# A change to a kernel

A Trainium2 kernel in Tile. Each change is traced through the code before it is run; then its result is given, and at the end why.

## The inputs

From the reference program:

~~~python
D_MODEL = 1024
BATCH = 1
SEQ = 2048
DEPTH = 2
GRID_W = 64
CTX_LEN = 256
D_MIX = D_MODEL
W_F = D_MIX // 4
W_ATT = D_MIX // 4
W_CONV = D_MIX // 4
W_POOL = D_MIX // 4
HEAD_DIM = 64
N_HEADS = W_ATT // HEAD_DIM
N_KV_HEADS = N_HEADS // 2
GQA = N_HEADS // N_KV_HEADS
KV_DIM = N_KV_HEADS * HEAD_DIM
ATT_SCALE = HEAD_DIM ** -0.5
ROPE_FREQS = HEAD_DIM // 4
ROPE_THETA = 10000.0
Q_BLOCK = 128
F_HEADS = 4
F_DIM = W_F // F_HEADS
CONV_W = 3
POOL_WINDOWS = (2, 4, 8, 16)
POOL_DIM = W_POOL // len(POOL_WINDOWS)
EPS = 1e-6
SPLIT_WIDTHS = (W_ATT, KV_DIM, KV_DIM, W_ATT, W_F, W_F, W_CONV, W_CONV, W_CONV, W_CONV, W_POOL, W_POOL)
D_IN = sum(SPLIT_WIDTHS)
kernel_name = "hymba_style_parallel_hybrid_dit"
_drawn_inputs = setup_inputs
def setup_inputs(seed: int = 0) -> dict:
    key = jax.random.key(seed)
    ks = jax.random.split(key, 20)
    f32 = jnp.float32
    nrm = lambda k, shape: jax.random.normal(k, shape, f32)
    return {
        "x": nrm(ks[0], (BATCH, SEQ, D_MODEL)),
        "c": nrm(ks[1], (BATCH, D_MODEL)),
        "ctx": nrm(ks[2], (BATCH, CTX_LEN, D_MODEL)),
        "c_ctx": nrm(ks[3], (D_MODEL,)),
        "w_mod": nrm(ks[4], (DEPTH, D_MODEL, 3 * D_MODEL)) * (0.5 * D_MODEL ** -0.5),
        "b_mod": nrm(ks[5], (DEPTH, 3 * D_MODEL)) * 0.02,
        "norm_g": 1.0 + 0.05 * nrm(ks[6], (DEPTH, D_MODEL)),
        "w_in": nrm(ks[7], (DEPTH, D_MODEL, D_IN)) * D_MODEL ** -0.5,
        "q_gain": 1.0 + 0.05 * nrm(ks[8], (DEPTH, HEAD_DIM)),
        "k_gain": 1.0 + 0.05 * nrm(ks[9], (DEPTH, HEAD_DIM)),
        "w_fourier": nrm(ks[10], (DEPTH, W_F, W_F)) * W_F ** -0.5,
        "conv_w": nrm(ks[11], (DEPTH, CONV_W, W_CONV)) * CONV_W ** -0.5,
        "conv_b": nrm(ks[12], (DEPTH, W_CONV)) * 0.02,
        "pool_w": nrm(ks[13], (DEPTH, len(POOL_WINDOWS), POOL_DIM, POOL_DIM)) * POOL_DIM ** -0.5,
        "pool_scale": 1.0 + 0.1 * nrm(ks[14], (DEPTH, W_POOL)),
        "w_out": nrm(ks[15], (DEPTH, D_MIX, D_MODEL)) * D_MIX ** -0.5,
    }
def setup_inputs(seed=0):
    import zlib
    import numpy as np
    out = dict(_drawn_inputs(seed))
    spreads = {}
    factors = {'ctx': 8.0,
     'c_ctx': 8.0,
     'b_mod': 2.788,
     'q_gain': 8.0,
     'k_gain': 8.0,
     'conv_b': 8.0,
     'pool_scale': 4.677}
    for name, (base, spread) in spreads.items():
        noise = np.random.default_rng([zlib.crc32(name.encode()), seed]).standard_normal(out[name].shape)
        drawn = base * np.exp(spread * noise) if base else spread * noise
        out[name] = __import__('jax').numpy.asarray(drawn.astype(out[name].dtype))
    for name, factor in factors.items():
        out[name] = (out[name] * factor).astype(out[name].dtype)
    return out
~~~

## The kernel

This version passes the check below. Parts that the changes do not touch are left out, as marked.

~~~python
import math
from contextlib import ExitStack
import numpy as np
import concourse.bass as bass
import concourse.tile as tile
from concourse import bass_isa, mybir
from concourse._compat import with_exitstack
F32 = mybir.dt.float32
F32R = mybir.dt.float32r
F16 = mybir.dt.float16
BF16 = mybir.dt.bfloat16
ACTF = mybir.ActivationFunctionType
# ... lines 13 to 16 left out
DEPTH = 2
D = 1024
KC = 8
NCTX = 256
SEQ = 2048
G = NCTX + SEQ
EPS = 1e-6
BLK = [(0, 256)] + [(256 + 512 * i, 512) for i in range(4)]
# ... lines 25 to 28 left out
R_C, R_L, L_ROWS = 0, 16, 42
R_G, R_BM, R_CW, R_CB, R_PS = 0, 8, 32, 38, 40
QW = 194
LOGIT = 4096.0
PSHIFT = 13.0 * math.log(2.0)
MROW = 2.0 ** 15
TINY = 1e-30
@with_exitstack
def hybrid_kernel(ctx: ExitStack, tc: tile.TileContext, T, out):
    nc = tc.nc
    PE, ACT, DVE, POOL, SP = nc.tensor, nc.scalar, nc.vector, nc.gpsimd, nc.sync
    def pool(name, bufs=1, **kw):
        return ctx.enter_context(tc.tile_pool(name=name, bufs=bufs, **kw))
    const = pool("const")
    slot = pool("slot", 26)
# ... lines 44 to 50 stand in the diff
        def bank(dt=F32):
            i[0] += 1
            tag = tags[i[0] % len(tags)]
            return banks[tag].tile([128, 2048 // mybir.dt.size(dt)], dt, tag=tag, name=tag)
        return bank
    st_bank, mx_bank, pv_bank, fl_bank = (ring(t) for t in ("st", "mx", "pv", "fl"))
    tok_bank, aux_bank, gate_bank = ring("st", "pv"), ring("mx", "fl"), ring("st", "fl")
    def big(shape, dt, name):
        return slot.tile(shape, dt, tag="s", name=name)
    def wst(shape, dt, name):
        return wst_p.tile(shape, dt, tag="wst", name=name)
    mixd = tc.dram_tile([8, 128, G], F32, name="mixd")
    zd = tc.dram_tile([8, 128, G], F32, name="zd")
    qd = tc.dram_tile([18, 128, 4, 192], F16, name="qd")
# ... lines 65 to 71 stand in the diff
    vrow = big([nvec, 128], F32, "vrow")
    SP.dma_start(out=vrow, in_=T["vecs"])
    id16 = const.tile([128, 128], F16, name="id16")
    DVE.tensor_copy(out=id16, in_=id32)
    nh = const.tile([128, 8], F32, name="nh")
    POOL.memset(nh, -0.5)
    ones = const.tile([128, 128], F32, name="ones")
    POOL.memset(ones, 1.0)
    vec = const.tile([128, nvec], F32, name="vec")
    pst = st_bank()
    PE.transpose(out=pst[:, 0:nvec], in_=vrow, identity=id32[0:nvec, 0:nvec])
    DVE.tensor_copy(out=vec, in_=pst[:, 0:nvec])
    sc32 = const.tile([128, KC, 2], F32, name="sc32")
    ACT.activation(out=sc32.rearrange("p k s -> p s k"), in_=vec[:, 0:16].rearrange("p (s k) -> p s k", s=2), func=ACTF.Silu)
    sc = const.tile([128, KC, 4], F32R, name="sc")
    ACT.copy(out=sc[:, :, 0:2], in_=sc32)
    DVE.tensor_tensor(out=sc[:, :, 2:4], in0=sc32, in1=sc[:, :, 0:2].bitcast(F32), op=ALU.subtract)
    gain = const.tile([128, DEPTH, 4, 64], F32, name="gain")
# ... lines 90 to 92 left out
    def col(L, r, n=1):
        o = R_L + L * L_ROWS + r
        return vec[:, o:o + n]
    def absmax(src, name="am"):
        mx = sm.tile([128, 1], F32, tag="mx", name="mx")
        DVE.tensor_reduce(out=mx, in_=src, axis=AX.X, op=ALU.max, apply_absolute_value=True)
        am = sm.tile([128, 1], F32, tag="am", name=name)
        POOL.partition_all_reduce(am, mx, 128, RED.absmax)
        return am
    def scales(am, top, tag):
        inv = sm.tile([128, 1], F32, tag=tag + "i", name=tag + "i")
        DVE.tensor_scalar(out=inv, in0=am, scalar1=TINY, scalar2=1.0 / top, op0=ALU.max, op1=ALU.mult)
        s = sm.tile([128, 1], F32, tag=tag + "s", name=tag + "s")
        DVE.reciprocal(s, inv)
        return s, inv
    def split_scaled(src, s, hi, lo):
        ACT.activation(out=hi, in_=src, func=ACTF.Copy, scale=s)
        DVE.scalar_tensor_tensor(out=lo, in0=src, scalar=s, in1=hi, op0=ALU.mult, op1=ALU.subtract)
    modT = {}
    def modulate(L, c, bank, tp, wide=256):
# ... lines 113 to 118 stand in the diff
            for j in range(2):
                k = 2 * i + j
                for f in range(0, 512, wide):
                    a = slice(f, f + wide)
                    hi = tp.tile([128, wide], F32R, tag="hi", name="wmh")
# ... lines 124 to 132 stand in the diff
        for j in range(4):
            PE.transpose(out=pt[:, j, :], in_=row[:, j * 128:(j + 1) * 128], identity=id32[0:4, 0:4])
        m = modT[L][:, 4 * c:4 * c + 4, :]
        DVE.tensor_tensor(out=m, in0=pt[:, :, 0:2], in1=col(L, R_BM + 4 * c, 4).unsqueeze(2).to_broadcast([128, 4, 2]), op=ALU.add)
        DVE.tensor_tensor(out=m, in0=pt[:, :, 2:4], in1=m, op=ALU.add)
    aff = {}
    def affine(L):
        m = modT[L]
        ab = mod_p.tile([128, 2, KC, 2], F32, tag="ab", name="ab")
        t = sm.tile([128, KC, 2], F32, tag="abt", name="abt")
        DVE.scalar_tensor_tensor(out=ab[:, 0], in0=m[:, 8:16, :], scalar=1.0,
                                 in1=col(L, R_G, 8).unsqueeze(2).to_broadcast([128, KC, 2]), op0=ALU.add, op1=ALU.mult)
        u = sm.tile([128, KC, 2], F32, tag="abu", name="abu")
        DVE.scalar_tensor_tensor(out=t, in0=ab[:, 0], scalar=-1.0, in1=ab[:, 0], op0=ALU.mult, op1=ALU.max)
        DVE.scalar_tensor_tensor(out=u, in0=m[:, 0:8, :], scalar=-1.0, in1=m[:, 0:8, :], op0=ALU.mult, op1=ALU.max)
        DVE.scalar_tensor_tensor(out=t, in0=t, scalar=32.0, in1=u, op0=ALU.mult, op1=ALU.add)
        am = absmax(t.rearrange("p k s -> p (k s)"))
        inv = mod_p.tile([128, 1], F32, tag="invh", name="invh")
        DVE.tensor_scalar(out=inv, in0=am, scalar1=TINY, scalar2=2.0 ** -14, op0=ALU.max, op1=ALU.mult)
        s = sm.tile([128, 1], F32, tag="sh", name="sh")
        DVE.reciprocal(s, inv)
        DVE.tensor_scalar(out=ab[:, 0], in0=ab[:, 0], scalar1=s, scalar2=None, op0=ALU.mult)
        DVE.tensor_scalar(out=ab[:, 1], in0=m[:, 0:8, :], scalar1=s, scalar2=None, op0=ALU.mult)
        aff[L] = (ab, inv)
    hT = {}
    def alloc_h(b):
        n = BLK[b][1]
        per = 2048 // n
        hT[b] = [[big([128, per, n], F16, f"h{b}{part}{i}") for i in range(KC // per)] for part in range(2)]
    def h_ap(b, part, k, t0, n, nk=1):
        per = 2048 // BLK[b][1]
        t = hT[b][part][k // per]
        return t[:, k % per, t0:t0 + n] if nk == 1 else t[:, k % per:k % per + nk, t0:t0 + n]
    def rms_scale(ss, n, count, tag):
        ms = sm.tile([128, 8], F32, tag=tag, name=tag)[:, 0:n]
        POOL.tensor_scalar(out=ms, in0=ss, scalar1=1.0 / count, scalar2=EPS, op0=ALU.mult, op1=ALU.add)
        POOL.tensor_tensor(out=ms, in0=ms, in1=nh[:, 0:n], op=ALU.pow)
        return ms
    def prep_tile(L, b, t, xt, tmp, psum):
        ab, _ = aff[L]
        s = 1 if b == 0 else 0
        xn = tmp.tile([128, D], F32, tag="xn", name="xn")
# ... lines 175 to 184 stand in the diff
                k = 4 * half + j
                PE.transpose(out=pt[:, j * 128:(j + 1) * 128], in_=xn[:, k * 128:(k + 1) * 128], identity=id32)
            h32 = tmp.tile([128, 4, 128], F32, tag="h32", name="h32")
            for j in range(4):
                k = 4 * half + j
                DVE.tensor_scalar(out=h32[:, j, :], in0=pt[:, j * 128:(j + 1) * 128], scalar1=ab[:, 0, k, s:s + 1],
                                  scalar2=ab[:, 1, k, s:s + 1], op0=ALU.mult, op1=ALU.add)
            hi = h_ap(b, 0, 4 * half, t * 128, 128, 4)
            ACT.copy(out=hi, in_=h32)
            POOL.tensor_tensor(out=h_ap(b, 1, 4 * half, t * 128, 128, 4), in0=h32, in1=hi, op=ALU.subtract)
    def load_w(L, g):
        st = wst([128, 1024], F32, "wst")
        SP.dma_start(out=st, in_=T["w_in"][L, g])
        am = absmax(st)
        s, m = scales(am, 2.0 ** 14, "w")
        w = wsp_p.tile([128, 2, KC, 128], F16, tag="w", name="w")
        split_scaled(st, s, w[:, 0].rearrange("p k f -> p (k f)"), w[:, 1].rearrange("p k f -> p (k f)"))
        inv = wsp_p.tile([128, 1], F32, tag="winv", name="winv")
        DVE.tensor_tensor(out=inv, in0=m, in1=aff[L][1], op=ALU.mult)
        return w, inv
    PASSES = ((0, 0), (1, 0), (0, 1))
    def feat_major(w, b, bank):
        n = BLK[b][1]
        ps = bank()[:, 0:n]
        for k in range(KC):
            for i, (wp, hp) in enumerate(PASSES):
                PE.matmul(out=ps, lhsT=w[:, wp, k, :], rhs=h_ap(b, hp, k, 0, n),
                          start=(k == 0 and i == 0), stop=(k == KC - 1 and i == 2))
            if k % 2:
                yield n
        return ps
    def tok_major(w, b):
        nt = BLK[b][1] // 128
        ps = tok_bank()[:, 0:nt * 128].rearrange("p (t f) -> p t f", f=128)
        for t in range(nt):
            for k in range(KC):
                for i, (wp, hp) in enumerate(PASSES):
                    PE.matmul(out=ps[:, t, :], lhsT=h_ap(b, hp, k, t * 128, 128), rhs=w[:, wp, k, :],
                              start=(k == 0 and i == 0), stop=(k == KC - 1 and i == 2))
# ... lines 224 to 227 left out
        DVE.tensor_reduce(out=stat[L][0][:, c:c + 1], in_=o, axis=AX.X, op=ALU.max, apply_absolute_value=True)
# ... lines 229 to 231 left out
    def token_groups(L, tp):
        mxs = mod_p.tile([128, 80], F32, tag="mxs", name="mxs")
        POOL.memset(mxs, 0.0)
        zms = mod_p.tile([128, 16], F32, tag="zms", name="zms")
        POOL.memset(zms, 0.0)
        vms = mod_p.tile([128, 8], F32, tag="vms", name="vms")
        POOL.memset(vms, 0.0)
# ... lines 239 to 241 left out
        def fourier_in(j, w, b):
            g0, n = BLK[b]
            ps = tok_major(w[0], b)
            u = buf("u")[:, 0:n].rearrange("p (t f) -> p t f", f=128)
            ACT.activation(out=u, in_=ps, func=ACTF.Copy, scale=w[1])
            SP.dma_start(out=ud[j, g0 // 128:(g0 + n) // 128].rearrange("t p f -> p t f"), in_=u)
        def values(w, b):
            g0, n = BLK[b]
            ps = tok_major(w[0], b)
            v = buf("vr")[:, 0:n]
            ACT.activation(out=v.rearrange("p (t f) -> p t f", f=128), in_=ps, func=ACTF.Copy, scale=w[1])
            DVE.tensor_reduce(out=vms[:, b:b + 1], in_=v, axis=AX.X, op=ALU.max, apply_absolute_value=True)
            SP.dma_start(out=vd[g0 // 128:(g0 + n) // 128].rearrange("t p f -> p t f"), in_=v.rearrange("p (t f) -> p t f", f=128))
        gm = sm.tile([128, 1], F32, tag="gm", name="gm")
        DVE.tensor_reduce(out=gm, in_=gain[:, L, 0, :], axis=AX.X, op=ALU.max, apply_absolute_value=True)
        gi = sm.tile([128, 1], F32, tag="gi", name="gi")
        DVE.tensor_scalar(out=gi, in0=gm, scalar1=TINY, scalar2=8.0 / 2.0 ** 14, op0=ALU.max, op1=ALU.mult)
        gs = sm.tile([128, 1], F32, tag="gs", name="gs")
        DVE.reciprocal(gs, gi)
        gk = sm.tile([128, 1], F32, tag="gk", name="gk")
        DVE.tensor_scalar(out=gk, in0=gm, scalar1=TINY, scalar2=LOGIT / 2.0 ** 14, op0=ALU.max, op1=ALU.mult)
        gq = tp.tile([128, 4, 64], F32, tag="gq", name="gq")
        DVE.tensor_scalar(out=gq[:, 0:2], in0=gain[:, L, 0:2], scalar1=gs, scalar2=None, op0=ALU.mult)
        DVE.tensor_scalar(out=gq[:, 2:4], in0=gain[:, L, 2:4], scalar1=gk, scalar2=None, op0=ALU.mult)
        def rope_table(b, key):
            i = 2 if key else 0
            if b == 0:
                return gq[:, i].unsqueeze(1).to_broadcast([128, 2, 64]), None
            tb = tp.tile([128, 2, 4, 64], F32, tag="rope", name="rope")
            t0 = (BLK[b][0] - NCTX) // 128
            SP.dma_start(out=tb, in_=T["k_rope"][:, :, t0:t0 + 4, :])
            for a in range(2):
                POOL.tensor_tensor(out=tb[:, a], in0=tb[:, a], in1=gq[:, i + a].unsqueeze(1).to_broadcast([128, 4, 64]), op=ALU.mult)
            return tb[:, 0], tb[:, 1]
        def heads(g, w, b, table):
            g0, n = BLK[b]
# ... lines 278 to 281 left out
            ACT.activation(out=sq.rearrange("p (t f) -> p t f", f=128), in_=ps, func=ACTF.Square, scale=w[1])
            ss = sm.tile([128, 8], F32, tag="ssq", name="ssq")[:, 0:2 * nt]
# ... lines 284 to 318 left out
        def block(b):
            on = b in layer_blocks(L)
            if on:
                for j in range(2):
                    fourier_in(j, wu[j], b)
            heads(K0, wk, b, rope_table(b, True))
            values(wv, b)
            if on:
                table = rope_table(b, False)
                for j in range(2):
                    heads(Q0 + j, wq[j], b, table)
        return block
    def gate_groups(L, tp):
        for row, g in enumerate((ZF, ZF + 1, ZA, ZA + 1, ZC, ZC + 1, ZP, ZP + 1)):
            wz, iz = load_w(L, g)
            for b in layer_blocks(L):
                g0, n = BLK[b]
                ps = yield from feat_major(wz, b, gate_bank)
                z = tp.tile([128, 512], F32, tag="z", name="z")[:, 0:n]
                ACT.activation(out=z, in_=ps, func=ACTF.Silu, scale=iz)
                if row in (Z_A, Z_A + 1):
                    c = stat[L][3]
                    DVE.tensor_reduce(out=stat[L][2][:, c:c + 1], in_=z, axis=AX.X, op=ALU.max, apply_absolute_value=True)
                    stat[L][3] += 1
                SP.dma_start(out=zd[row, :, g0:g0 + n], in_=z)
    def local_groups(L, tp):
        blocks = layer_blocks(L)
# ... lines 346 to 349 left out
        def halo(t, prev, b, w):
# ... lines 351 to 357 left out
            if last and w == 16:
                POOL.memset(t[:, 16 + n:24 + n], 0.0)
        for j in range(2):
# ... lines 361 to 364 left out
            for b in blocks:
                g0, n = BLK[b]
                first, last = ends(b)
                pt, pb = tb, bb
                lo = 0 if first else -8
                hi = n if last else n - 8
                w = hi - lo
                z = ebuf("zc")[:, 0:w]
                SP.dma_start(out=z, in_=zd[Z_C + j, :, g0 + lo:g0 + hi])
                ps = yield from feat_major(wc, b, fl_bank)
                c_sb = ebuf("c_sb")
                ACT.activation(out=c_sb[:, 0:n], in_=ps, func=ACTF.Copy, scale=ic)
                ps = yield from feat_major(wh, b, fl_bank)
# ... lines 378 to 380 left out
                ps = yield from feat_major(wb, b, fl_bank)
                bb = ebuf("bb")
                ACT.activation(out=bb[:, 8:8 + n], in_=ps, func=ACTF.Copy, scale=ib)
                halo(bb, pb, b, 8)
                y = ebuf("y")[:, 0:w]
                c0 = 16 + lo
                POOL.tensor_scalar(out=y, in0=tb[:, c0:c0 + w], scalar1=col(L, R_CW + 2 + j), scalar2=col(L, R_CB + j),
                                   op0=ALU.mult, op1=ALU.add)
                DVE.scalar_tensor_tensor(out=y, in0=tb[:, c0 - 1:c0 - 1 + w], scalar=col(L, R_CW + j), in1=y, op0=ALU.mult, op1=ALU.add)
                DVE.scalar_tensor_tensor(out=y, in0=tb[:, c0 + 1:c0 + 1 + w], scalar=col(L, R_CW + 4 + j), in1=y, op0=ALU.mult, op1=ALU.add)
                POOL.tensor_tensor(out=y, in0=y, in1=bb[:, 8 + lo:8 + hi], op=ALU.mult)
                POOL.tensor_tensor(out=y, in0=y, in1=z, op=ALU.mult)
                track(L, y)
                SP.dma_start(out=mixd[MO_C + j, :, g0 + lo:g0 + hi], in_=y)
        for j in range(2):
            wu, iu = load_w(L, UP + j)
            pw32 = tp.tile([128, 128], F32, tag="pw32", name="pw32")
            POOL.memset(pw32, 0.0)
            for i in range(2):
                SP.dma_start(out=pw32[64 * i:64 * i + 64, 64 * i:64 * i + 64], in_=T["pool_w"][L, 2 * j + i])
            pw = tp.tile([128, 2, 128], F32R, tag="pw", name="pw")
            ACT.copy(out=pw[:, 0], in_=pw32)
            DVE.tensor_tensor(out=pw[:, 1], in0=pw32, in1=pw[:, 0].bitcast(F32), op=ALU.subtract)
            ub = None
            for b in blocks:
                g0, n = BLK[b]
                first, last = ends(b)
                pu = ub
                lo = 0 if first else -8
                hi = n if last else n - 8
                w = hi - lo
                z = ebuf("zp")[:, 0:w]
                SP.dma_start(out=z, in_=zd[Z_P + j, :, g0 + lo:g0 + hi])
                ps = yield from feat_major(wu, b, fl_bank)
                ub = ebuf("ub")
                ACT.activation(out=ub[:, 16:16 + n], in_=ps, func=ACTF.Copy, scale=iu)
                halo(ub, pu, b, 16)
                c0, c1 = 16 + lo, 16 + hi
                W = ebuf("W")
                def add(o, src, d, a, e, p0=0, p1=128):
                    POOL.tensor_tensor(out=o[p0:p1, a:e], in0=src[p0:p1, a - d[0]:e - d[0]], in1=src[p0:p1, a + d[1]:e + d[1]], op=ALU.add)
                A = ebuf("A")
                if j == 0:
                    add(W, ub, (1, 0), c0, c1, 0, 64)
                    add(A, ub, (1, 0), c0 - 1, c1 + 1, 64, 128)
                    add(W, A, (1, 1), c0, c1, 64, 128)
                else:
                    add(A, ub, (1, 0), c0 - 7, c1 + 7)
                    B = ebuf("B")
                    add(B, A, (1, 1), c0 - 6, c1 + 6)
                    add(W, B, (2, 2), c0, c1, 0, 64)
                    add(A, B, (2, 2), c0 - 4, c1 + 4, 64, 128)
                    add(W, A, (4, 4), c0, c1, 64, 128)
                if first:
                    POOL.tensor_tensor(out=W[:, c0:c0 + 8], in0=W[:, c0:c0 + 8], in1=edge[:, j, 0:8], op=ALU.mult)
                if last:
                    POOL.tensor_tensor(out=W[:, c1 - 8:c1], in0=W[:, c1 - 8:c1], in1=edge[:, j, 8:16], op=ALU.mult)
                DVE.scalar_tensor_tensor(out=W[:, c0:c1], in0=W[:, c0:c1], scalar=invw[:, j:j + 1], in1=ub[:, c0:c1], op0=ALU.mult, op1=ALU.subtract)
                dh = tp.tile([128, 520], F32R, tag="dh", name="dh")
                dl = tp.tile([128, 520], F32R, tag="dl", name="dl")
                ACT.copy(out=dh[:, 0:w], in_=W[:, c0:c1])
                DVE.tensor_tensor(out=dl[:, 0:w], in0=W[:, c0:c1], in1=dh[:, 0:w].bitcast(F32), op=ALU.subtract)
                o = ebuf("o")[:, 0:w]
                for a, e in ((0, min(w, 512)), (512, w)):
                    if e <= a:
                        continue
                    ps = fl_bank()[:, 0:e - a]
                    PE.matmul(out=ps, lhsT=pw[:, 0], rhs=dh[:, a:e], start=True, stop=False)
                    PE.matmul(out=ps, lhsT=pw[:, 1], rhs=dh[:, a:e], start=False, stop=False)
                    PE.matmul(out=ps, lhsT=pw[:, 0], rhs=dl[:, a:e], start=False, stop=True)
                    DVE.scalar_tensor_tensor(out=o[:, a:e], in0=ps, scalar=col(L, R_PS + j), in1=z[:, a:e], op0=ALU.mult, op1=ALU.mult)
                track(L, o)
                SP.dma_start(out=mixd[MO_P + j, :, g0 + lo:g0 + hi], in_=o)
    def split_r(dst, src, act_in=None):
        ACT.copy(out=dst[0], in_=src)
        DVE.tensor_tensor(out=dst[1], in0=src, in1=dst[0].bitcast(F32), op=ALU.subtract)
# ... lines 457 to 463 stand in the diff
        for cs in range(2):
            for j in range(2):
                ps = mx_bank()[:, 0:256]
                PE.matmul(out=ps, lhsT=cd[:, cs, :], rhs=wf[:, j, :], start=True, stop=True)
                split_r((wms[0][:, cs, j, :], wms[1][:, cs, j, :]), ps)
        def dft(dst, terms, n):
            ps = mx_bank()[:, 0:256]
            k = 0
            for data, table in terms:
                for dp, tp_ in ((0, 0), (0, 1), (1, 0)):
                    PE.matmul(out=ps, lhsT=data[:, dp, :], rhs=table[:, tp_, :], start=(k == 0), stop=(k == 3 * len(terms) - 1))
                    k += 1
            split_r(dst, ps)
        c = math.cos(math.pi / 4)
        c1, c3 = math.cos(math.pi / 8), math.cos(3 * math.pi / 8)
        pq = {}
        for j in range(2):
            us = [ub([128, 8, 128], F32, f"u{j}{i}") for i in range(2)]
            for i in range(2):
                SP.dma_start(out=us[i], in_=ud[j, 2 + 8 * i:10 + 8 * i].rearrange("t p f -> p t f"))
            oo = ub([128, 8, 128], F32, "oo")
            cd_ = ub([128, 8, 128], F32, "cd_")
            tmp = ub([128, 8, 128], F32, "ftmp")
# ... lines 487 to 491 left out
            AD, SU = ALU.add, ALU.subtract
            tt(oo[:, 1:8], us[0][:, 1:8], us[1][:, 7:0:-1], SU)
            tt(ee[:, 1:8], us[0][:, 1:8], us[1][:, 7:0:-1], AD, POOL)
            tt(oo[:, 0], us[0][:, 0], us[1][:, 0], SU)
            tt(ee[:, 0], us[0][:, 0], us[1][:, 0], AD, POOL)
            tt(ab_[:, 1:4], ee[:, 1:4], ee[:, 7:4:-1], AD, POOL)
            tt(ab_[:, 4:7], ee[:, 1:4], ee[:, 7:4:-1], SU)
            tt(cd_[:, 1:4], oo[:, 1:4], oo[:, 7:4:-1], SU, POOL)
# ... lines 500 to 507 left out
            def piece(name):
                return tp.tile([128, 128], F32, tag="t32", name=name)
            def emit(k):
                dtab = tp.tile([128, 384], F32, tag="dtab", name="dtab")
                SP.dma_start(out=dtab, in_=T["k_dft"][k])
                tab = tp.tile([128, 2, 384], F32R, tag="tab", name="tab")
                split_r((tab[:, 0], tab[:, 1]), dtab)
                trd = tp.tile([128, 2, 128], F32R, tag="td", name="trd")
                split_r((trd[:, 0], trd[:, 1]), tr[k])
                terms = [(trd, tab[:, :, 128:384])]
                if k in ti:
                    tid = tp.tile([128, 2, 128], F32R, tag="td", name="tid")
                    split_r((tid[:, 0], tid[:, 1]), ti[k])
                    terms.append((tid, tab[:, :, 0:256]))
# ... lines 522 to 530 left out
            yield
# ... lines 532 to 546 left out
            yield
# ... lines 548 to 554 left out
            yield
# ... lines 556 to 558 left out
            yield
# ... lines 560 to 578 left out
        if L == 0:
# ... lines 580 to 584 left out
            tab = ub([128, 2, 2, 256], F32R, "tabc")
            split_r((tab[:, 0], tab[:, 1]), tab32)
            pqs = [ub([128, 2, 2, 256], F32R, f"pqc{i}") for i in range(2)]
            for j in range(2):
                for k in range(2):
                    t32 = tp.tile([128, 128], F32, tag="t32", name="t32")
                    DVE.tensor_tensor(out=t32, in0=uc[:, j, 0, :], in1=uc[:, j, 1, :], op=ALU.subtract if k else ALU.add)
                    td = tp.tile([128, 2, 128], F32R, tag="td", name="td")
                    split_r((td[:, 0], td[:, 1]), t32)
                    dft((pqs[0][:, j, k, :], pqs[1][:, j, k, :]), [(td, tab[:, :, k, :])], 256)
            for f in range(2):
                e, osb = mix_channels(wm, f, lambda hl, j, s: pqs[hl][:, j, :, 128 * s:128 * s + 128], 2, tp)
# ... lines 597 to 603 left out
        for f in range(2):
            ys = [ub([128, 1024], F32, f"y{i}") for i in range(2)]
            yv = [y.rearrange("p (a k) -> p k a", k=16) for y in ys]
            for grp, nk in ((0, 4), (1, 4), (2, 1)):
                e, osb = mix_channels(wm, f, lambda hl, j, s: pq[j, grp, hl][:, 0:nk, 128 * s:128 * s + 128], nk, tp)
# ... lines 609 to 625 left out
    def mix_channels(wm, f, src, nk, tp):
# ... lines 627 to 634 left out
        osb = tp.tile([128, 4, 128], F32, tag="osb", name="osb")[:, 0:nk]
        ACT.copy(out=osb, in_=part(1))
        return part(0), osb
    def keys_values(L, tp):
# ... lines 639 to 642 left out
        DVE.tensor_copy(out=vinv, in_=vi)
        vmk = mod_p.tile([128, 1], F32, tag="vmk", name="vmk")
        DVE.tensor_copy(out=vmk, in_=vm)
# ... lines 646 to 655 left out
        for b in range(5):
            g0, n = BLK[b]
            nt = n // 128
            t0 = g0 // 128
            kr = tp.tile([128, 4, 256], F16, tag="zt", name="kr")[:, 0:nt]
# ... lines 661 to 672 left out
            vr = tp.tile([128, 3, 2, 64], F32, tag="zt", name="vr")
# ... lines 674 to 678 left out
    class Head:
        def __init__(self, L, kvs, b, h, tp):
            self.L, self.kvs, self.b, self.h, self.tp = L, kvs, b, h, tp
        def front(self):
            b, h, tp, kvs = self.b, self.h, self.tp, self.kvs
            g0, n = BLK[b]
            nt = n // 128
            kv = h // 2
            qb = tp.tile([128, 4, QW], F16, tag="qb", name="qb")[:, 0:nt]
# ... lines 688 to 691 left out
            qhh = tp.tile([128, 512], F16, tag="qhh", name="qhh")[:, 0:n]
# ... lines 693 to 695 left out
            mp = sm.tile([128, 4, 5], F32, tag="mp", name="mp")
# ... lines 697 to 708 left out
            qlm = tp.tile([128, 512], F16, tag="qlm", name="qlm")[:, 0:n]
# ... lines 710 to 716 left out
        def main(self):
# ... lines 718 to 721 left out
            qhh, qlm = self.q
# ... lines 723 to 725 left out
            def values(kt, lo):
                v = V[kt // 6][:, kt % 6, kv, :]
                for t in range(nt):
                    p = parts[kt][lo][:, t * 128:(t + 1) * 128]
                    if lo:
                        PE.matmul(out=pv[t // 2][:, t % 2, 0:66], lhsT=p, rhs=v[:, 0:66], start=False, stop=(kt == nk - 1), skip_group_check=True)
                    else:
                        PE.matmul(out=pv[t // 2][:, t % 2, :], lhsT=p, rhs=v, start=(kt == 0 and t % 2 == 0), stop=False, skip_group_check=True)
            for kt in range(nk + 2):
                if kt < nk:
                    ps = st_bank()[:, 0:n]
                    PE.matmul(out=ps, lhsT=self.k_tile(0, kt), rhs=qhh, start=True, stop=False)
                    PE.matmul(out=ps, lhsT=self.k_tile(1, kt)[0:65, :], rhs=qlm[0:65, :], start=False, stop=True)
                    p32 = tp.tile([128, 512], F32, tag="p32", name="p32")[:, 0:n]
                    ph = tp.tile([128, 512], F16, tag="ph", name="ph")[:, 0:n]
                    pl = tp.tile([128, 512], F16, tag="pl", name="pl")[:, 0:n]
                    ACT.activation(out=ph, in_=ps, func=ACTF.Exp, scale=1.0 / LOGIT)
                    ACT.activation(out=p32, in_=ps, func=ACTF.Exp, scale=1.0 / LOGIT)
                    DVE.tensor_tensor(out=pl, in0=p32, in1=ph, op=ALU.subtract)
                    parts[kt] = ph, pl
# ... lines 746 to 749 left out
                if kt < nk:
                    yield
            self.acc = acc = tp.tile([128, 4, 130], F32, tag="acc", name="acc")[:, 0:nt]
            for i in range(len(pv)):
                ACT.copy(out=acc[:, 2 * i:2 * i + 2, :], in_=pv[i])
        def back(self, o32):
            L, b, h, tp, acc = self.L, self.b, self.h, self.tp, self.acc
            g0, n = BLK[b]
            nt = n // 128
            if h % 2 == 0:
                o32[0] = tp.tile([128, 4, 128], F32, tag="o32", name="o32")[:, 0:nt]
            o = o32[0]
            rc = sm.tile([128, 4], F32, tag="rc", name="rc")[:, 0:nt]
            DVE.reciprocal(rc, acc[:, :, 64])
            DVE.tensor_scalar(out=rc, in0=rc, scalar1=self.kvs["vinv"], scalar2=None, op0=ALU.mult)
            POOL.tensor_tensor(out=acc[:, :, 0:64], in0=acc[:, :, 0:64], in1=acc[:, :, 66:130], op=ALU.add)
            DVE.tensor_tensor(out=o[:, :, h % 2 * 64:h % 2 * 64 + 64], in0=acc[:, :, 0:64], in1=rc.unsqueeze(2).to_broadcast([128, nt, 64]), op=ALU.mult)
            if h % 2:
                j = h // 2
                zt = tp.tile([128, 512], F32, tag="zt", name="zt")[:, 0:n]
                SP.dma_start(out=zt, in_=zd[Z_A + j, :, g0:g0 + n])
                pt = mx_bank()
                for t in range(nt):
                    PE.transpose(out=pt[:, t * 128:(t + 1) * 128], in_=o[:, t, :], identity=id32)
                DVE.tensor_tensor(out=zt, in0=pt[:, 0:n], in1=zt, op=ALU.mult)
                SP.dma_start(out=mixd[MO_A + j, :, g0:g0 + n], in_=zt)
    def attention(heads):
        o32 = [None]
        for _ in heads[0].front():
            pass
        for i, hd in enumerate(heads):
            ahead = heads[i + 1].front() if i + 1 < len(heads) else iter(())
            for j, _ in enumerate(hd.main()):
                if j == 1 and i:
                    heads[i - 1].back(o32)
                if j % 3 == 0:
                    next(ahead, 0)
                yield
            for _ in ahead:
                pass
        heads[-1].back(o32)
    wo, gate, fm = [], {}, {}
    def project_setup(L, kvs):
        mxs, _, zms, _, _ = stat[L]
        zm = absmax(zms)
        mm = absmax(mxs)
        m = sm.tile([128, 1], F32, tag="mm", name="mm")
        DVE.tensor_tensor(out=m, in0=zm, in1=kvs["vm"], op=ALU.mult)
        DVE.tensor_tensor(out=m, in0=m, in1=mm, op=ALU.max)
        fs, fi = scales(m, 2.0 ** 14, "f")
        f = mod_p.tile([128, 1], F32, tag="f", name="f")
        DVE.tensor_copy(out=f, in_=fs)
        fm["f"] = f
        s, wi = fm["wo"]
        for k in MIX_ROWS:
            st = wst([128, 1024], F32, "wst")
            SP.dma_start(out=st, in_=T["w_out"][L, k])
            w = big([128, 2, 1024], F16, f"wo{k}")
            split_scaled(st, s, w[:, 0], w[:, 1])
            wo.append(w)
        fm["inv"] = mod_p.tile([128, 1], F32, tag="oinvk", name="oinvk")
        DVE.tensor_tensor(out=fm["inv"], in0=fi, in1=wi, op=ALU.mult)
    def out_scale(L):
        del wo[:]
        wmx = sm.tile([128, 8], F32, tag="wmx", name="wmx")
        for k in range(KC):
            st = wst([128, 1024], F32, "wst")
            SP.dma_start(out=st, in_=T["w_out"][L, k])
            DVE.tensor_reduce(out=wmx[:, k:k + 1], in_=st, axis=AX.X, op=ALU.max, apply_absolute_value=True)
        m = absmax(wmx)
        wi = mod_p.tile([128, 1], F32, tag="woi", name="woi")
        DVE.tensor_scalar(out=wi, in0=m, scalar1=TINY, scalar2=2.0 ** -14, op0=ALU.max, op1=ALU.mult)
        s = mod_p.tile([128, 1], F32, tag="wos", name="wos")
# ... lines 823 to 871 stand in the diff
                return
    def chain(*gens):
        for g in gens:
            yield from g
    SP.dma_start(out=gain, in_=T["gains"].partition_broadcast(128))
    SP.dma_start(out=edge, in_=T["k_edge"])
# ... lines 878 to 901 stand in the diff
        for i in range(total):
            steps(gen, 1)
            for j, (g, n) in enumerate(others):
# ... lines 905 to 955 stand in the diff
    f8 = np.float64
    f4 = np.float32
    c = {"k_id": np.eye(128, dtype=f4)}
    inv = (f4(10000.0) ** (-np.arange(16, dtype=f4) / f4(16))).astype(f4)
    pos = np.arange(SEQ)
    row = ((pos // 64).astype(f4)[:, None] * inv).astype(f8)
    cl = ((pos % 64).astype(f4)[:, None] * inv).astype(f8)
    cos = np.concatenate([np.cos(row), np.cos(cl)] * 2, 1)
    sin = np.concatenate([np.sin(row), np.sin(cl)], 1)
    sin = np.concatenate([-sin, sin], 1)
    rope = np.stack([cos, sin]).reshape(2, 16, 128, 64).transpose(2, 0, 1, 3)
    c["k_rope"] = np.ascontiguousarray(rope).astype(f4)
    n1 = np.arange(128)[:, None]
    k1 = np.arange(128)[None]
    dft = []
    for k in range(9):
        a = 2 * np.pi * ((n1 * (k + 16 * k1)) % 2048) / 2048.0
        dft.append(np.concatenate([-np.sin(a), np.cos(a), np.sin(a)], 1) / math.sqrt(2048.0))
    c["k_dft"] = np.stack(dft).astype(f4)
    dft = []
    for k in range(2):
        a = 2 * np.pi * ((n1 * (k + 2 * k1)) % 256) / 256.0
        dft.append(np.concatenate([np.cos(a), np.sin(a)], 1) / 16.0)
# ... lines 979 to 986 left out
    edge = np.ones((128, 2, 16))
    invw = np.zeros((128, 2))
    for i, w in enumerate((2, 4, 8, 16)):
        j, r = i // 2, slice(64 * (i % 2), 64 * (i % 2) + 64)
        left, right = w // 2, w - 1 - w // 2
        invw[r, j] = 1.0 / w
        for p in range(8):
            edge[r, j, p] = w / (min(p, left) + right + 1.0)
            edge[r, j, 8 + p] = w / (left + 1.0 + min(7 - p, right))
# ... lines 996 to 998 left out
def kernel(**inputs):
    import concourse.bacc as _bacc
    from concourse.bass_utils import run_bass_kernel_spmd as _run
    a = {k: np.asarray(v) for k, v in inputs.items()}
# ... lines 1003 to 1007 left out
    w_in = a["w_in"][:, :, cols].reshape(DEPTH, KC, 128, -1, 128).transpose(0, 3, 2, 1, 4)
    w_mod = a["w_mod"].reshape(DEPTH, KC // 2, 2, 128, 6, 512).transpose(0, 4, 1, 3, 2, 5)
    rows = [a["c"].reshape(8, 128), a["c_ctx"].reshape(8, 128)]
    for L in range(DEPTH):
        rows += [a["norm_g"][L].reshape(8, 128), a["b_mod"][L].reshape(24, 128), a["conv_w"][L].reshape(6, 128),
                 a["conv_b"][L].reshape(2, 128), a["pool_scale"][L].reshape(2, 128)]
    ins = {
        "x": a["x"].reshape(SEQ, D),
        "ctx": a["ctx"].reshape(NCTX, D),
        "vecs": np.concatenate(rows, 0),
        "gains": np.stack([a["q_gain"][:, perm], a["q_gain"][:, swap], a["k_gain"][:, perm], a["k_gain"][:, swap]], 1),
        "w_in": w_in.reshape(DEPTH, -1, 128, 1024),
        "w_mod": w_mod.reshape(DEPTH, 6, KC // 2, 128, 1024),
        "w_out": a["w_out"].reshape(DEPTH, KC, 128, D),
# ... lines 1022 to 1024 left out
    ins.update(_constants())
    nc = _bacc.Bacc("TRN2", target_bir_lowering=False, num_devices=1)
    arrays, T = {}, {}
    for name, v in ins.items():
        v = np.ascontiguousarray(v)
        arrays[f"in_{name}_dram"] = v
        T[name] = nc.dram_tensor(f"in_{name}_dram", v.shape, mybir.dt.from_np(v.dtype), kind="ExternalInput").ap()
    out = nc.dram_tensor("out_0_dram", (SEQ, D), F32, kind="ExternalOutput").ap()
    with tile.TileContext(nc) as tc:
        hybrid_kernel(tc, T, out)
    r = _run(nc, [arrays], core_ids=[0])
    return r.results[0]["out_0_dram"].reshape(1, SEQ, D)
~~~

## The check

Each version is built for the chip and then run in the instruction-level simulator with its race detector on. The run must end, and the outputs must be finite and agree with the reference within bounds. A version can fail by a data race, a semaphore race, a deadlock, NaN or inf, wrong values, a read of memory that it has not written, or a refusal by the build. The simulator fills memory that was never written with NaN and refuses most reads of bytes that still belong to an earlier tile. Tile gives a tile its slot at its first write; tiles of one tag take their slots in the order in which the code first writes them, while other ready work may be reordered; a deadlock over slots is found when the kernel is built.

## Change 1, to the kernel above

~~~diff
--- before.py
+++ after.py
@@ -44,7 +44,7 @@
     wst_p = pool("wst", 4)
     wsp_p = pool("wsp", 6)
     mod_p = pool("mod", 2)
-    sm = pool("sm", 4)
+    sm = pool("sm", 3)
     banks = {tag: pool("ps_" + tag, 2, space=PSUM) for tag in ("st", "mx", "pv", "fl")}
     def ring(*tags):
         i = [0]
@@ -65,7 +65,7 @@
     kd = tc.dram_tile([18, 128, 256], F16, name="kd")
     vd = tc.dram_tile([18, 128, 128], F32, name="vd")
     ud = tc.dram_tile([2, 18, 128, 128], F32, name="ud")
-    xd = tc.dram_tile([SEQ, D], F32, name="xd")
+    xd = tc.dram_tile([G, D], F32, name="xd")
     id32 = const.tile([128, 128], F32, name="id32")
     SP.dma_start(out=id32, in_=T["k_id"])
     nvec = R_L + DEPTH * L_ROWS
@@ -113,6 +113,11 @@
         if L not in modT:
             modT[L] = mod_p.tile([128, 24, 2], F32, tag="modT", name="modT")
         o = bank()
+        late = []
+        def product(k, f, hi, lo):
+            a = slice(f, f + wide)
+            PE.matmul(out=o[0:4, a], lhsT=sc[:, k, :], rhs=hi, start=(k == 0 and f == 0), stop=False, skip_group_check=True)
+            PE.matmul(out=o[0:2, a], lhsT=sc[:, k, 0:2], rhs=lo, start=False, stop=(k == KC - 1), skip_group_check=True)
         for i in range(KC // 2):
             w = (big if wide == 512 else wst)([128, 2, 512], F32, "wm")
             SP.dma_start(out=w, in_=T["w_mod"][L, c, i].rearrange("p (k f) -> p k f", k=2))
@@ -124,9 +129,11 @@
                     ACT.copy(out=hi, in_=w[:, j, a])
                     lo = tp.tile([128, wide], F32R, tag="lo", name="wml")
                     DVE.tensor_tensor(out=lo, in0=w[:, j, a], in1=hi.bitcast(F32), op=ALU.subtract)
-                    PE.matmul(out=o[0:4, a], lhsT=sc[:, k, :], rhs=hi, start=(k == 0 and f == 0), stop=False, skip_group_check=True)
-                    PE.matmul(out=o[0:2, a], lhsT=sc[:, k, 0:2], rhs=lo, start=False, stop=(k == KC - 1), skip_group_check=True)
+                    if late:
+                        product(*late.pop())
+                    late.append((k, f, hi, lo))
             yield
+        product(*late.pop())
         row = big([4, 512], F32, "row") if wide == 512 else tp.tile([4, 512], F32, tag="row", name="row")
         DVE.tensor_copy(out=row, in_=o[0:4])
         pt = bank()[:, 0:16].rearrange("p (g r) -> p g r", r=4)
@@ -175,10 +182,7 @@
         ss = sm.tile([128, 1], F32, tag="ss", name="ss")
         ACT.activation(out=xn, in_=xt, func=ACTF.Square, accum_out=ss)
         rstd = rms_scale(ss, 1, D, "rx")
-        if L == 0:
-            ACT.activation(out=xn, in_=xt, func=ACTF.Copy, scale=rstd)
-        else:
-            POOL.tensor_scalar(out=xn, in0=xt, scalar1=rstd, scalar2=1.0, op0=ALU.mult, op1=ALU.mult)
+        ACT.activation(out=xn, in_=xt, func=ACTF.Copy, scale=rstd)
         for half in range(2):
             pt = psum()
             for j in range(4):
@@ -457,7 +461,7 @@
     def fourier(L, tp):
         def ub(shape, dt, name):
             return tp.tile(shape, dt, tag="u", name=name)
-        wf = tp.tile([128, 2, 256], F32, tag="wf", name="wf")
+        wf = ub([128, 2, 256], F32, "wf")
         SP.dma_start(out=wf, in_=T["w_fourier"][L].rearrange("(j p) f -> p j f", p=128))
         wms = [tp.tile([128, 2, 2, 256], F32R, tag="wm", name=f"wm{i}") for i in range(2)]
         wm = lambda hl, cs, j, f: wms[hl][:, cs, j, 128 * f:128 * f + 128]
@@ -823,49 +827,53 @@
         DVE.reciprocal(s, wi)
         fm["wo"] = s, wi
     def set_gate(L, s_, tp):
+        dg = tp.tile([128, 8, 128], F32, tag="mix", name="dg")
+        DVE.tensor_tensor(out=dg, in0=id32.unsqueeze(1).to_broadcast([128, 8, 128]),
+                          in1=modT[L][:, 16:24, s_].unsqueeze(2).to_broadcast([128, 8, 128]), op=ALU.mult)
         g = tp.tile([128, 1024], F32, tag="gate", name="gate")
         for half in range(2):
             pg = fl_bank()
-            for j in range(4):
-                k = 4 * half + j
-                dg = tp.tile([128, 128], F32, tag="dg", name="dg")
-                DVE.tensor_scalar(out=dg, in0=id32, scalar1=modT[L][:, 16 + k, s_:s_ + 1], scalar2=None, op0=ALU.mult)
-                PE.matmul(out=pg[:, j * 128:(j + 1) * 128], lhsT=ones, rhs=dg, start=True, stop=True)
+            PE.matmul(out=pg, lhsT=ones, rhs=dg[:, 4 * half:4 * half + 4, :].rearrange("p j f -> p (j f)"), start=True, stop=True)
             ACT.activation(out=g[:, half * 512:(half + 1) * 512], in_=pg, func=ACTF.Copy, scale=fm["inv"])
         gate[0] = g
-    def project(L, b, tp):
-        g0, n = BLK[b]
+    def source(L, tok):
+        if L > 0:
+            return xd[tok:tok + 128]
+        return T["ctx"][tok:tok + 128] if tok < NCTX else T["x"][tok - NCTX:tok - NCTX + 128]
+    def project(L, blocks, tp):
         f = fm["f"]
-        if b < 2:
-            set_gate(L, 1 if b == 0 else 0, tp)
-        for t in range(n // 128):
-            tok = g0 + t * 128
+        toks = [BLK[b][0] + t * 128 for b in blocks for t in range(BLK[b][1] // 128)]
+        def load(tok):
             mx = tp.tile([128, 8, 128], F32, tag="mix", name="mix")
             SP.dma_start(out=mx, in_=mixd[:, :, tok:tok + 128].rearrange("c p t -> p c t"))
             xt = tp.tile([128, D], F32, tag="x", name="xt")
-            if L == 0:
-                SP.dma_start(out=xt, in_=T["ctx"][tok:tok + 128] if b == 0 else T["x"][tok - NCTX:tok - NCTX + 128])
-            else:
-                SP.dma_start(out=xt, in_=xd[tok - NCTX:tok - NCTX + 128])
+            SP.dma_start(out=xt, in_=source(L, tok))
             ml = tp.tile([128, 2, 8, 128], F16, tag="ml", name="ml")
             split_scaled(mx, f, ml[:, 0], ml[:, 1])
+            return xt, ml
+        for i, tok in enumerate(toks):
+            s_ = 1 if tok < NCTX else 0
+            if gate.get("s") != (L, s_):
+                set_gate(L, s_, tp)
+                gate["s"] = (L, s_)
+            if i == 0:
+                ahead = load(tok)
+            xt, ml = ahead
+            if i + 1 < len(toks):
+                ahead = load(toks[i + 1])
             for half in range(2):
                 ps = fl_bank()
                 for k in range(KC):
-                    for i, (wp, mp) in enumerate(PASSES):
+                    for j, (wp, mp) in enumerate(PASSES):
                         PE.matmul(out=ps, lhsT=ml[:, mp, k, :], rhs=wo[k][:, wp, half * 512:(half + 1) * 512],
-                                  start=(k == 0 and i == 0), stop=(k == KC - 1 and i == 2))
+                                  start=(k == 0 and j == 0), stop=(k == KC - 1 and j == 2))
+                    if k % 2:
+                        yield
+                h = slice(half * 512, (half + 1) * 512)
                 ot = tp.tile([128, 512], F32, tag="ot", name="ot")
-                DVE.tensor_tensor(out=ot, in0=ps, in1=gate[0][:, half * 512:(half + 1) * 512], op=ALU.mult)
-                POOL.tensor_tensor(out=xt[:, half * 512:(half + 1) * 512], in0=xt[:, half * 512:(half + 1) * 512], in1=ot, op=ALU.add)
-            if L == DEPTH - 1:
-                SP.dma_start(out=out[tok - NCTX:tok - NCTX + 128], in_=xt)
-            else:
-                if b > 0:
-                    SP.dma_start(out=xd[tok - NCTX:tok - NCTX + 128], in_=xt)
-                if t == 0:
-                    alloc_h(b)
-                prep_tile(L + 1, b, t, xt, tp, mx_bank)
+                DVE.tensor_tensor(out=ot, in0=ps, in1=gate[0][:, h], op=ALU.mult)
+                DVE.tensor_tensor(out=xt[:, h], in0=xt[:, h], in1=ot, op=ALU.add)
+            SP.dma_start(out=out[tok - NCTX:tok - NCTX + 128] if L == DEPTH - 1 else xd[tok:tok + 128], in_=xt)
     def steps(gen, n):
         for _ in range(n):
             if next(gen, 0) == 0:
@@ -878,24 +886,23 @@
     SP.dma_start(out=invw, in_=T["k_invw"])
     SP.dma_start(out=cd, in_=T["k_cd"])
     TOKEN = {"s": 4, "ko": 1, "qo": 1, "rope": 1, "gq": 1}
+    def prep(L, b, tp, psum):
+        alloc_h(b)
+        g0, n = BLK[b]
+        for t in range(n // 128):
+            xt = tp.tile([128, D], F32, tag="x", name="xt")
+            SP.dma_start(out=xt, in_=source(L, g0 + t * 128))
+            prep_tile(L, b, t, xt, tp, psum)
     with ExitStack() as st:
-        tp = TagPool(st, tc, "s0", {**TOKEN, "s": 4, "rope": 1, "x": 4, "xn": 2, "h32": 2, "hi": 2, "lo": 2})
+        tp = TagPool(st, tc, "s0", {**TOKEN, "x": 4, "xn": 2, "h32": 2, "hi": 2, "lo": 2})
         for _ in chain(*(modulate(0, c, aux_bank, tp, 512) for c in range(4))):
             pass
         affine(0)
-        def prep(b):
-            alloc_h(b)
-            g0, n = BLK[b]
-            for t in range(n // 128):
-                tok = g0 + t * 128
-                xt = tp.tile([128, D], F32, tag="x", name="xt")
-                SP.dma_start(out=xt, in_=T["ctx"][tok:tok + 128] if b == 0 else T["x"][tok - NCTX:tok - NCTX + 128])
-                prep_tile(0, b, t, xt, tp, aux_bank)
-        prep(0)
+        prep(0, 0, tp, aux_bank)
         block = token_groups(0, tp)
         for b in range(5):
             if b + 1 < 5:
-                prep(b + 1)
+                prep(0, b + 1, tp, aux_bank)
             block(b)
     def spread(gen, others, total):
         done = [0] * len(others)
@@ -905,51 +912,54 @@
                 k = n * (i + 1) // total
                 steps(g, k - done[j])
                 done[j] = k
-        for g in [gen] + [g for g, _ in others]:
+        for g, _ in others:
             steps(g, 1 << 30)
     for L in range(DEPTH):
         blocks = layer_blocks(L)
         nb = len(blocks)
         with ExitStack() as st:
-            fp = TagPool(st, tc, f"f{L}", {"u": 5, "wm": 2, "wf": 1, "t32": 3, "td": 3, "osb": 1, "dtab": 1, "tab": 1,
-                                           "pq800": 1, "pq801": 1, "pq810": 1, "pq811": 1, "z": 2, "row": 1, "hi": 1, "lo": 1})
+            fp = TagPool(st, tc, f"f{L}", {"u": 5, "wm": 2, "t32": 3, "td": 3, "osb": 1, "dtab": 1, "tab": 1,
+                                           "pq800": 1, "pq801": 1, "pq810": 1, "pq811": 1, "z": 2, "row": 1, "hi": 2, "lo": 2})
             mods = chain(*(modulate(i, c, pv_bank, fp) for i, c in ([(0, 4), (0, 5)] + [(1, c) for c in range(6)] if L == 0 else [])))
-            spread(gate_groups(L, fp), [(fourier(L, fp), 30), (mods, 40)], 8 * 4 * nb)
+            spread(gate_groups(L, fp), [(fourier(L, fp), 30), (mods, 40)], 8 * 4 * nb + 1)
             if L == 0:
                 affine(1)
+        right = ExitStack()
+        ap = TagPool(right, tc, f"a{L}", {"qb": 2, "o32": 1, "qhh": 2, "qlm": 2, "p32": 2, "ph": 3, "pl": 3, "acc": 1, "zt": 2}, "right")
         with ExitStack() as st:
-            ap = TagPool(st, tc, f"a{L}", {"qb": 3, "o32": 1, "qhh": 2, "qlm": 2, "p32": 2, "ph": 3, "pl": 3, "acc": 1, "zt": 2,
-                                           "e": 9, "pw32": 1, "pw": 1, "dh": 1, "dl": 1})
-            fill = local_groups(L, ap)
+            lp = TagPool(st, tc, f"l{L}", {"e": 9, "pw32": 1, "pw": 1, "dh": 1, "dl": 1})
+            fill = local_groups(L, lp)
             steps(fill, 2 * 4)
             kvs = keys_values(L, ap)
             out_scale(L)
             att = attention([Head(L, kvs, b, h, ap) for b in blocks for h in range(4)])
-            n = 16 * 18 + (8 if L == 0 else 0)
-            total = 8 * 4 * nb - 8
-            end = n * 7 // 8
-            for i in range(n):
-                steps(att, 1)
-                if i < end:
-                    steps(fill, total * (i + 1) // end - total * i // end)
-                if i == end:
-                    steps(fill, 1 << 30)
-                    project_setup(L, kvs)
+            early = blocks[:-2]
+            n = sum(4 * (2 if b == 0 else 18) for b in early)
+            spread(att, [(fill, 8 * 4 * nb - 8)], n)
+        with ExitStack() as st:
+            tp = TagPool(st, tc, f"p{L}", {"mix": 1, "ml": 2, "ot": 1, "gate": 1, "x": 2})
+            project_setup(L, kvs)
+            steps(att, 12)
+            spread(att, [(project(L, early, tp), sum(BLK[b][1] // 16 for b in early))], 2 * 72 - 12)
             steps(att, 1)
-        with ExitStack() as st:
-            tags = {"mix": 1, "ml": 2, "ot": 1, "gate": 1, "dg": 1, "x": 3}
+            right.close()
+            late = project(L, blocks[-2:], tp)
             if L + 1 < DEPTH:
-                tags.update({"xn": 1, "h32": 1, **TOKEN})
-            tp = TagPool(st, tc, f"p{L}", tags)
-            if L + 1 < DEPTH:
-                block = token_groups(L + 1, tp)
-            for b in blocks:
-                project(L, b, tp)
-                if L + 1 < DEPTH:
-                    block(b)
+                with ExitStack() as st2:
+                    sp = TagPool(st2, tc, f"s{L + 1}", {**TOKEN, "s": 3, "x": 2, "xn": 1, "h32": 1}, "right")
+                    block = token_groups(L + 1, sp)
+                    for b in range(5):
+                        prep(L + 1, b, sp, mx_bank)
+                        if b == 2:
+                            steps(late, 1 << 30)
+                        steps(late, 16)
+                        if b:
+                            block(b - 1)
+                    block(4)
+            steps(late, 1 << 30)
 class TagPool:
-    def __init__(self, st, tc, name, bufs):
-        self.p = {k: st.enter_context(tc.tile_pool(name=f"{name}_{k}", bufs=n, reuse_waits="tile")) for k, n in bufs.items()}
+    def __init__(self, st, tc, name, bufs, side=None):
+        self.p = {k: st.enter_context(tc.tile_pool(name=f"{name}_{k}", bufs=n, side=side, reuse_waits="tile")) for k, n in bufs.items()}
     def tile(self, shape, dt, tag, name):
         return self.p[tag].tile(shape, dt, tag=tag, name=name)
 def _constants():
~~~

### Trace

1. The hunks in order.
- `sm` goes from 4 to 3 buffers per tag.
- `xd` grows from [2048,1024] to [2304,1024].
- `modulate` delays each matmul pair by one trip through `late` (tags hi, lo; bank `o`).
- `prep_tile` scales on ACT for both layers.
- `wf` moves to tag u.
- `set_gate` builds one `dg` [128,8,128] in tag mix and runs two 512-wide matmuls.
- `project` becomes a prefetching generator.
- `prep` takes a layer and reads `source`.
- `spread` no longer exhausts its first generator.
- Pools f, a and p are resized, l and s1 are split off from a and p, with a and s1 on the right side.
- Layer-1 prep is interleaved with the late projection.

2. `modulate`. Does the delay break the start flag? Width 256 gives trips (k0,f0), (k0,f256), (k1,f0) and so on. The first `product` is (0,0) with `start=True`. It clears the bits of the whole 2 KiB bank for quadrant 0, as the Trainium skill states under PSUM. The product (0,256) then finds clear bits and overwrites, and later ones add. The last pair, (7,256), is issued by `product(*late.pop())` before `in_=o[0:4]` is read. The `lo` matmul covers rows 0:2, which the earlier `hi` matmul of the same columns wrote.

3. Slots for hi and lo. At trip n the tile of n-1 is pending while n is written, so two are live. Both pools give `"hi": 2, "lo": 2`. The tile of n-2 had its product traced before. `w` is read only by ACT and DVE, so `late` does not hold it.

4. `wf` in tag u (5 slots of 4096 B; `wf` needs 2048). Its last printed readers are the `rhs=wf[:, j, :]` matmuls, traced before `us` is written. Its slot frees without waiting on any later u tile.

5. `set_gate`. `dg[p,k,f] = id[p,f]*mod[p,k]`. With `ones` stationary, output column 128j+f is mod[f, 4·half+j], the same layout as before. The matmul is 512 fp32 columns, exactly one bank. DVE reads SBUF inputs that both start at partition 0. Tag mix has one slot: at L=0, i=2, the mix tile of token tile 2 was already read by `split_scaled` at i=1, so the new `dg` can take the slot. The old gate's last reader is token tile 1's multiply, also traced before.

6. `project` prefetch. Live at trip i are xt(i) and xt(i+1), with `x` 2, and ml(i) and ml(i+1), with `ml` 2. xt(i-1) is freed by its store, traced before load(i+1). The inner index is now j, and `i + 1 < len(toks)` is tested before the inner loop, so it is safe. `gate["s"]` goes (0,1), (0,0), then (1,0). The late L=0 part keeps the gate tile from the p0 pool, which is still open.

7. Attention counts. Block 0 gives 4·2 = 8 yields and each other block 4·18 = 72. For L=0, early = 0,1,2 gives n = 152; then come 12 and 132, total 296 = 8+4·72. The added `steps(att, 1)` runs the final `back`. Does early projection read `mixd` before attention wrote it? After 152 yields, head 11 lacks its `back`; it runs at `j == 1` of head 12, inside `steps(att, 12)`, before `spread` starts the projection. For L=1, taking blocks 1 to 4 as the old 16·18 count implies, 144+12+132 = 288 holds likewise.

8. Fill and gate counts. `local_groups` yields 24nb+8nb = 32nb, of which 8 were taken, leaving the passed 32nb-8; `spread` then exhausts it before `project_setup` reads `mxs`. `gate_groups` yields 32nb; since `spread` no longer finishes it, the `+ 1` runs its last SiLU and store. Early projection is 10 token tiles × 8 = 80 yields, equal to 16+32+32, and is exhausted too.

9. `xd` ordering. Prep(1,0), (1,1) and (1,2) read rows 0 to 1279, written by early projection. Late covers blocks 3 and 4 with 64 yields: 16 after prep 0, 16 after prep 1, and everything at `if b == 2`. Prep(1,3) is traced after that, so its reads of rows 1280 onward see traced writers. Context rows now exist, since L=0 stores `xd[tok:tok+128]` for token 0 onward. At L=1, tok ≥ 256 keeps `out[tok - NCTX...]` in range.

10. A suspended `ps` in fl. At 16 late steps, token tile 1's second half holds an fl bank whose reader is traced later. Prep uses `mx_bank` and `tok_major` uses st/pv. Printed token code takes no fl bank, and that reader needs only matmuls already issued. Some lines of `heads` are left out.

11. The 26 big slots. Layer-1 h takes 2+4·4 = 18, and wo takes 8, so 26. K and V are last read by attention, finished before `prep(L + 1, 0`. wo ends with late at b==2. `load_w` holds six weights against `wsp` 6. In mod, modT, mxs, zms and vms have at most two layers live against 2.

12. Reduced tags. `sm` 3: the printed worst case is `am` in `project_setup`, two live. qb 2: the fronts run at most one head ahead. s 3 in s1: `fourier_in` and `values` use one at a time, but most of the body of `heads` is left out, so its live count cannot be formed. ph and pl stay at 3, which covers kt, kt-1 and kt-2.

13. Space. The f pools lose 2048 B (`wf`) and gain 1024+1024 for hi and lo: net zero. `sm` shrinks. p holds 4096+8192+2048+4096+8192 = 26624 B. Beside the right-side pools, at roughly 26 to 28 KB by visible shapes, that is near 54 KB, like the f stage. The full total cannot be formed, as const and some shapes are left out.

14. Pool nesting. a opens right, l opens and closes left, p opens left, a closes, s1 opens right and closes, p closes. Each side is last-in first-out. Attention's last tile is traced before `right.close()`, and no later line uses `ap`.

15. `prep_tile` on ACT is the form that L=0 already used, with a [128,1] `rstd` pointer and SBUF operands; the numbers stay the same in kind.

16. Weighing. No printed line gives a fault. The riskiest new access is prep(1,3) reading `xd`, closed by `steps(late, 1 << 30)` at b==2. What remains is a slot deadlock in unseen lines (s 3, `sm` 3), then space. The forecast is that it should pass.

Verdict before the run: it passes the check (chance of passing: 79 in 100).

### Result

The version passed the check.

## Why change 1 passed

A near version produced NaN or inf:

~~~text
NonfiniteError: mixd_87 has 16384 nan elements, 12.5%
~~~

From that version to this one:

~~~diff
--- before.py
+++ after.py
@@ -942,4 +942,5 @@
             steps(att, 12)
             spread(att, [(project(L, early, tp), sum(BLK[b][1] // 16 for b in early))], 2 * 72 - 12)
+            steps(att, 1)
             right.close()
             late = project(L, blocks[-2:], tp)
~~~

The easiest place to break is the end of attention. `attention` runs `heads[-1].back(o32)` only after its last yield. At layer 0 it yields 2·4 + 4·72 = 296 times. The calls take 152, 12 and 2·72 − 12 = 132, which is exactly 296, so the generator is left at its last yield. `spread` ends with `for g, _ in others:` and does not exhaust `att`. The added `steps(att, 1)` resumes it once more. That resumption finishes the last head's `values` and `acc`, and runs the final `back`, which stores `mixd[MO_A + j, :, g0:g0 + n]` with j = 1 for block 4.

Without it, nothing ever writes those bytes. `load` in the late projection reads `mixd[:, :, tok:tok + 128]`, which is 128·8·128 = 131072 elements. One missing row of eight is 128·128 = 16384, or 12.5%. The message gives both figures. It names `mixd` but not the row; the row follows from the code and is likely met first at layer 0.

The deciding rule is the check's own: never-written memory is NaN. The generator count comes from the code. A chip would read whatever DRAM held there and project it into block 4 (not run).

The trace in hindsight. The forecast was right. Step 7 decided it: it counted 8+4·72 yields and noted that "The added `steps(att, 1)` runs the final `back`". It did not single this out as the main risk; step 16 named the `xd` read instead. The pass settles the doubts of steps 12 and 13: `s` 3, `sm` 3 and the SBUF total build. Step 10 and step 12 leaned on the left-out lines of `heads`, and step 7 took blocks 1 to 4 for layer 1 from the old count.

To carry over. When a driver stops exhausting a generator and steps it by an exact yield count instead, check that one more resumption runs the code after the last yield before anything reads what that code stores.
